# A change to a kernel

A Trainium2 kernel in raw Bass. Each change is traced through the code before it is run; then its result is given, and at the end why.

## The inputs

From the reference program:

~~~python
D_MODEL = 1024
BATCH = 1
SEQ = 128
DEPTH = 1
DEC_BATCH = 1
DEC_SEQ = 512
PAST_LEN = 128
GRID_W = 64
HEAD_DIM = 64
N_HEADS = 8
N_KV_HEADS = 2
ATTN_W = N_HEADS * HEAD_DIM
KV_W = N_KV_HEADS * HEAD_DIM
D_CONV = D_MODEL // 2
MIX_W = ATTN_W + D_CONV
IN_W = ATTN_W + 2 * KV_W + 2 * D_CONV
CONV_WIDTH = 31
CONV_PAD = CONV_WIDTH // 2
Q_BLOCK = 128
ROPE_THETA = 10000.0
ROPE_AXIS_DIM = HEAD_DIM // 2
N_EXPERTS = 16
CAPACITY_FACTOR = 2
D_FF_EXPERT = 1024
EPS = 1e-6
kernel_name = "hybrid_dit_gqa_conformer_ecmoe_step"
_drawn_inputs = setup_inputs
def setup_inputs(seed: int = 0) -> dict:
    key = jax.random.key(seed)
    ks = jax.random.split(key, 24)
    f32 = jnp.float32
    nrm = lambda k, s, sc: jax.random.normal(k, s, f32) * sc
    gain = lambda k, s: 1.0 + 0.05 * jax.random.normal(k, s, f32)
    return {
        "x_prompt": nrm(ks[0], (BATCH, SEQ, D_MODEL), 1.0),
        "x_sample": nrm(ks[1], (DEC_BATCH, DEC_SEQ, D_MODEL), 1.0),
        "c": nrm(ks[2], (DEC_BATCH, D_MODEL), 1.0),
        "c_ctx": nrm(ks[3], (D_MODEL,), 1.0),
        "cache_k": nrm(ks[4], (DEC_BATCH, DEPTH, PAST_LEN, N_KV_HEADS, HEAD_DIM), 1.0),
        "cache_v": nrm(ks[5], (DEC_BATCH, DEPTH, PAST_LEN, N_KV_HEADS, HEAD_DIM), 1.0),
        "w_mod": nrm(ks[6], (DEPTH, D_MODEL, 6 * D_MODEL), 0.5 * D_MODEL ** -0.5),
        "b_mod": nrm(ks[7], (DEPTH, 6 * D_MODEL), 0.01),
        "g_pre_mix": gain(ks[8], (DEPTH, D_MODEL)),
        "g_post_mix": gain(ks[9], (DEPTH, D_MODEL)),
        "g_pre_ffn": gain(ks[10], (DEPTH, D_MODEL)),
        "g_post_ffn": gain(ks[11], (DEPTH, D_MODEL)),
        "w_in": nrm(ks[12], (DEPTH, D_MODEL, IN_W), D_MODEL ** -0.5),
        "q_norm": gain(ks[13], (DEPTH, HEAD_DIM)),
        "k_norm": gain(ks[14], (DEPTH, HEAD_DIM)),
        "conv_w": nrm(ks[15], (DEPTH, CONV_WIDTH, D_CONV), CONV_WIDTH ** -0.5),
        "conv_b": nrm(ks[16], (DEPTH, D_CONV), 0.01),
        "conv_ln_g": gain(ks[17], (DEPTH, D_CONV)),
        "conv_ln_b": nrm(ks[18], (DEPTH, D_CONV), 0.01),
        "w_out": nrm(ks[19], (DEPTH, MIX_W, D_MODEL), MIX_W ** -0.5),
        "w_router": nrm(ks[20], (DEPTH, D_MODEL, N_EXPERTS), D_MODEL ** -0.5),
        "w_gate": nrm(ks[21], (DEPTH, N_EXPERTS, D_MODEL, D_FF_EXPERT), D_MODEL ** -0.5),
        "w_up": nrm(ks[22], (DEPTH, N_EXPERTS, D_MODEL, D_FF_EXPERT), D_MODEL ** -0.5),
        "w_down": nrm(ks[23], (DEPTH, N_EXPERTS, D_FF_EXPERT, D_MODEL), D_FF_EXPERT ** -0.5),
    }
def setup_inputs(seed=0):
    import zlib
    import numpy as np
    out = dict(_drawn_inputs(seed))
    spreads = {}
    factors = {'g_post_ffn': 3.901, 'q_norm': 8.0, 'conv_b': 2.798, 'conv_ln_b': 2.85}
    for name, (base, spread) in spreads.items():
        noise = np.random.default_rng([zlib.crc32(name.encode()), seed]).standard_normal(out[name].shape)
        drawn = base * np.exp(spread * noise) if base else spread * noise
        out[name] = __import__('jax').numpy.asarray(drawn.astype(out[name].dtype))
    for name, factor in factors.items():
        out[name] = (out[name] * factor).astype(out[name].dtype)
    return out
~~~

## The kernel

This version passes the check below. Parts that the changes do not touch are left out, as marked.

~~~python
import numpy as np
import concourse.bass as bass
import concourse.mybir as mybir
P = 128
D = 1024
KC = D // P
NLAT, NCTX = 512, 128
NTOK = NLAT + NCTX
LT = NLAT // P
NT = NTOK // P
HD, NH, NKV = 64, 8, 2
AW, KVW, DC = NH * HD, NKV * HD, 512
CC = DC // P
TAPS, PAD = 31, 15
NE, F = 16, 1024
CL, CP = 2 * NLAT // NE, 2 * NCTX // NE
CS = CL + CP
EPS = 1e-6
PRODS = 3
HALF = 512
MOD_CHUNKS = 6 * KC
RING = 8
# ... lines 23 to 28 stand in the diff
TILES = [4, 0, 1, 2, 3]
SCAT0 = 16 * NT
def tok(i):
    return slice(i * P, (i + 1) * P)
def ycols(i):
    return slice(CTX_Y, CTX_Y + P) if i == LT else slice(i * P, (i + 1) * P)
def build(nc, a, outs):
    F32, U32 = mybir.dt.float32, mybir.dt.uint32
    ALU, ACT, AX = mybir.AluOpType, mybir.ActivationFunctionType, mybir.AxisListType
    def sb(name, shape, dt=F32):
        return nc.alloc_sbuf_tensor(name, shape, dt)
    def sem(name):
        return nc.alloc_semaphore(name)
    ring = sb("ring", [P, RING, KC * HALF])
    scratch = ring[:, PRE:RING, :].rearrange("p s n -> p (s n)")
    xn = scratch[:, 0:NT * D].rearrange("p (t d) -> p t d", d=D)
    xjunk = scratch[:, NT * D:(NT + 1) * D]
# ... lines 46 to 48 left out
    prob = scratch[:, at:at + 2 * NTOK].rearrange("p (b n) -> p b n", n=NTOK); at += 2 * NTOK
    probT = scratch[:, at:at + 4 * NTOK].rearrange("p (b n) -> p b n", n=NTOK); at += 2 * NTOK
# ... lines 51 to 90 left out
    nmax = sb("nmax", [P, NT * NH])
    rsum = sb("rsum", [P, NT * NH])
    rinv = sb("rinv", [P, NT, NH])
    rt_max = sb("rt_max", [P, NT])
    rt_sum = sb("rt_sum", [P, NT])
    rt_inv = sb("rt_inv", [P, NT])
    rt_exp = sb("rt_exp", [P, 2, NE])
    aff = sb("aff", [P, 2, NE])
# ... lines 99 to 107 stand in the diff
    modrow_b = rows[:, :, 0:HALF]
    cos = rows[:, 0, 0:NT * HD].rearrange("p (t d) -> p t d", d=HD)
    sin = rows[:, 0, NT * HD:2 * NT * HD].rearrange("p (t d) -> p t d", d=HD)
    gain = rows[:, 1, 0:NTOK]
    kcache = rows[:, 0, 640:640 + KVW]
    prow = rows[:, 0, 768:768 + P]
    cw_rows = rows[:, 0, 896:896 + P]
    pick2 = rows[0:2, 1, 640:640 + 2 * P].rearrange("p (g n) -> p g n", n=P)
    wra = cond[:].rearrange("p k n -> p (k n)").rearrange("p (g k e) -> p g k e", g=2, e=NE)
# ... lines 117 to 133 stand in the diff
    PROWS = PCND + 2 * KC
    table = nc.dram_tensor("norm_rows", [NTOK, D], F32).ap()
    accum = nc.dram_tensor("expert_sum", [NTOK, D], F32).ap()
    y_prompt, y_sample, new_k, new_v = outs
    x_rows = [a["x_sample"][0, tok(i), :] for i in range(LT)] + [a["x_prompt"][0]]
    y_rows = [y_sample[0, tok(i), :] for i in range(LT)] + [y_prompt[0]]
    w_mod, w_in, w_out = a["w_mod"][0], a["w_in"][0], a["w_out"][0]
    def cols(w, c0, n):
        return w[:, c0:c0 + n].rearrange("(k p) n -> p k n", p=P)
    GT0 = AW + 2 * KVW + DC
    pre_units = ([cols(w_mod, n * HALF, HALF) for n in range(4)]
                 + [cols(w_in, GT0, DC), cols(w_in, AW + 2 * KVW, DC)]
                 + [cols(w_in, AW, 2 * KVW), cols(w_in, 0, AW)]
                 + [cols(w_mod, n * HALF, HALF) for n in range(4, 12)]
                 + [cols(w_out, n * HALF, HALF) for n in range(2)])
    U_GT, U_A, U_KV, U_Q, U_MOD, U_WO = 4, 5, 6, 7, 8, 16
# ... lines 150 to 156 stand in the diff
    x_in = [sem(f"x_in{i}") for i in range(NT)]
    params_in, cw_in, tab_in, wr_in, kc_in, vc_in = (
        sem(n) for n in ("params_in", "cw_in", "tab_in", "wr_in", "kc_in", "vc_in"))
    ident_in = sem("ident_in")
    consts = sem("consts")
    pT, pcols = sem("pT"), sem("pcols")
    cond_tanh, cond_ok = sem("cond_tanh"), sem("cond_ok")
    mod_mm, mod_ok, mod_raw = sem("mod_mm"), sem("mod_ok"), sem("mod_raw")
    ss_ok, rs_ok, xn_ok = sem("ss_ok"), sem("rs_ok"), sem("xn_ok")
    xT_mm, hT_act, hT_dve = sem("xT_mm"), sem("hT_act"), sem("hT_dve")
    glu_mm, gt_ok, glu_ok, pads = sem("glu_mm"), sem("gt_ok"), sem("glu_ok"), sem("pads")
    prod_ok, add_ok, modrow_ok, modrow_mm = sem("prod_ok"), sem("add_ok"), sem("modrow_ok"), sem("modrow_mm")
    rowsum_ok, rep_ok, rinvT_mm, rinvT_ok = sem("rowsum_ok"), sem("rep_ok"), sem("rinvT_mm"), sem("rinvT_ok")
    ln_ms, ln_rsT, wra_ok, shr_mm, shr_ok, rb_mm, rb_ok = (
        sem(n) for n in ("ln_ms", "ln_rsT", "wra_ok", "shr_mm", "shr_ok", "rb_mm", "rb_ok"))
    small_in = sem("small_in")
    conv_dve, conv_pool, pool_step = sem("conv_dve"), sem("conv_pool"), sem("pool_step")
    qkv_mm, qkv_cp, qk_sq, qk_ss, qk_rs, rope_ok = (
        sem(n) for n in ("qkv_mm", "qkv_cp", "qk_sq", "qk_ss", "qk_rs", "rope_ok"))
    gain_ok = sem("gain_ok")
    qkT_mm, qkT_cp = sem("qkT_mm"), sem("qkT_cp")
    g_mm, g_ok = sem("g_mm"), sem("g_ok")
    s_mm, max_ok, exp_ok, t_mm, pt_dve, pt_act, pv_mm = (
        sem(n) for n in ("s_mm", "max_ok", "exp_ok", "t_mm", "pt_dve", "pt_act", "pv_mm"))
    o_norm, ot_mm, ot_ok = sem("o_norm"), sem("ot_mm"), sem("ot_ok")
    ln_mm, ln_cen, ln_sq_ok, ln_rs_ok, ln_yn, ln_th, conv_ok = (
        sem(n) for n in ("ln_mm", "ln_cen", "ln_sq_ok", "ln_rs_ok", "ln_yn", "ln_th", "conv_ok"))
    out_mm, oss_ok, ors_ok, x1_ok, xss_ok, xrs_ok, xn2_ok = (
        sem(n) for n in ("out_mm", "oss_ok", "ors_ok", "x1_ok", "xss_ok", "xrs_ok", "xn2_ok"))
    table_in = [sem("table_in0"), sem("table_in1")]
    x2T_mm, h2_act, h2_dve, rt_mm, rt_mx, rt_ex, aff_ok, affT_mm, affT_ok = (
        sem(n) for n in ("x2T_mm", "h2_act", "h2_dve", "rt_mm", "rt_mx", "rt_ex", "aff_ok", "affT_mm", "affT_ok"))
    top_ok, topT_mm, slots_ok, picked = sem("top_ok"), sem("topT_mm"), sem("slots_ok"), sem("picked")
# ... lines 190 to 195 stand in the diff
    fin_in = [sem(f"fin_in{i}") for i in range(NT)]
    fss_ok, frs_ok, fin_ok, y_done, kv_done = (
        sem(n) for n in ("fss_ok", "frs_ok", "fin_ok", "y_done", "kv_done"))
    act_step, dve_step, zero_ok = sem("act_step"), sem("dve_step"), sem("zero_ok")
    def stepper(eng, s):
        count = [0]
        def step(ins):
            count[0] += 1
            ins.then_inc(s, 1)
            eng.wait_ge(s, count[0])
        return step
    heads = [(t, i, h) for t, i in enumerate(TILES) for h in range(NH)]
# ... lines 208 to 217 left out
    s_buf = {st: 2 * (k % 2) for k, st in enumerate(stages)}
# ... lines 219 to 222 left out
    def _(sp):
        sp.dma_start(prow[PCND:PCND + KC, :], a["c"][0].rearrange("(c p) -> c p", p=P)).then_inc(params_in, 16)
        sp.dma_start(prow[PCND + KC:PROWS, :], a["c_ctx"].rearrange("(c p) -> c p", p=P)).then_inc(params_in, 16)
        for r, name, n in ((PB_MOD, "b_mod", MOD_CHUNKS), (PG, "g_pre_mix", KC), (PG + KC, "g_post_mix", KC)):
            sp.dma_start(prow[r:r + n, :], a[name][0].rearrange("(c p) -> c p", p=P)).then_inc(params_in, 16)
        for n, src in enumerate(pre_units):
            if n == 2:
                for i in range(NT):
                    sp.dma_start(x[:, i, :], x_rows[i]).then_inc(x_in[i], 16)
# ... lines 232 to 248 stand in the diff
            sp.dma_start(fin[:, i, :], accum[tok(i), :]).then_inc(fin_in[i], 16)
        for i in range(NT):
            sp.wait_ge(fin_ok, i + 1)
            sp.dma_start(y_rows[i], fin[:, i, :]).then_inc(y_done, 16)
        sp.wait_ge(y_done, 16 * NT)
    @block.gpsimd
    def _(pool):
        step = stepper(pool, pool_step)
# ... lines 257 to 264 left out
        def root(n, src, dst, scale, ready, value, done):
            pool.wait_ge(ready, value)
            tmp = ms[:, n[0]:n[1]]
            step(nc.gpsimd.tensor_scalar(tmp, src, scale, EPS, ALU.mult, ALU.add))
            nc.gpsimd.tensor_tensor(dst, tmp, nhalf[:].to_broadcast([P, n[1] - n[0]]), ALU.pow).then_inc(done, 1)
# ... lines 270 to 277 left out
        def conv(n):
            for k in range(taps[0], min(TAPS, taps[0] + n)):
# ... lines 280 to 282 left out
                nc.gpsimd.tensor_tensor(y[:, CC - 1, :], y[:, CC - 1, :], taps_out[:, k % PRODS, :], ALU.add).then_inc(add_ok, 1)
# ... lines 284 to 293 left out
        pool.sem_inc(conv_pool, 1)
        for t in range(NT):
            if t == 3:
                pool.wait_ge(ln_ms, 1)
                nc.gpsimd.tensor_tensor(ln_rs[:], ln_m[:], nhalf[:].to_broadcast([P, NT]), ALU.pow).then_inc(ln_rs_ok, 1)
# ... lines 299 to 303 left out
            nc.gpsimd.tensor_copy(rinv_rep.rearrange("p (h d) -> p h d", d=HD),
                                  rinv[:, t, :].unsqueeze(2).to_broadcast([P, NH, HD])).then_inc(rep_ok, 1)
        for t in range(NT):
            for n, ready, done in ((NT + t, oss_ok, ors_ok), (2 * NT + t, xss_ok, xrs_ok)):
                pool.wait_ge(ready, 2 * (t + 1))
                step(nc.gpsimd.tensor_scalar(ms[:, n:n + 1], ss[:, n:n + 1], EPS, ss2[:, n:n + 1], ALU.add, ALU.add))
                nc.gpsimd.tensor_tensor(rs[:, n:n + 1], ms[:, n:n + 1], nhalf[:], ALU.pow).then_inc(done, 1)
        def gather(q, value, gvalue, first):
            pool.wait_ge(picked, value)
            if not first:
                pool.wait_ge(xgT_mm, gvalue)
            pool.sem_inc(pool_turn, 1)
            nc.gpsimd.indirect_dma_start(
                out=xg[0:CS, q % 2, :], out_offset=None, in_=table,
                in_offset=bass.IndirectOffsetOnAxis(ap=idx_of[q][:, :1], axis=0)).then_inc(gathered[q % 2], 16)
        pool.wait_ge(table_in[0], 16 * 3)
        pool.wait_ge(table_in[1], 16 * 2)
        gather(0, 1, 0, True)
        gather(1, 2, 0, True)
        def group(b, last):
            for q in range(GROUP):
                e = b * GROUP + q
# ... lines 326 to 332 stand in the diff
                    out=accum, out_offset=bass.IndirectOffsetOnAxis(ap=idx_of[q][:, :1], axis=0),
                    in_=ys[:, q % 2, :], in_offset=None, compute_op=ALU.add).then_inc(scattered, 16)
        with pool.Fori(0, NE // GROUP - 1) as b:
            group(b, False)
        group(NE // GROUP - 1, True)
        for i in range(NT):
            n = 3 * NT + i
            pool.wait_ge(fss_ok, i + 1)
            nc.gpsimd.tensor_scalar(ms[:, n:n + 1], ss[:, n:n + 1], 1.0 / D, EPS, ALU.mult, ALU.add).then_inc(pool_fin, 1)
# ... lines 342 to 344 left out
    def _(act):
        step = stepper(act, act_step)
# ... lines 347 to 357 left out
        for h in range(NH + NKV):
            src = a["q_norm" if h < NH else "k_norm"]
            act.dma_start(gain[:, h * HD:(h + 1) * HD], src[0:1, :].to_broadcast([P, HD])).then_inc(tab_in, 16)
        act.dma_start(wr[:], a["w_router"][0].rearrange("(k p) e -> p k e", p=P)).then_inc(wr_in, 16)
        act.wait_ge(pcols, 1)
        nc.scalar.activation(cond_t[:], pcol[:, PCND:PROWS], ACT.Tanh, scale=0.5).then_inc(cond_tanh, 1)
        for i in range(NT):
            act.wait_ge(x_in[i], 16)
            step(nc.scalar.activation(xjunk, x[:, i, :], ACT.Square, accum_out=ss[:, i:i + 1]))
            act.sem_inc(ss_ok, 1)
        def mod_rows(m, bank, dst):
# ... lines 369 to 371 left out
            nc.scalar.activation(dst[:, m % 2, :], ps[:, bank, :], ACT.Copy).then_inc(modrow_ok, 1)
# ... lines 373 to 376 left out
        for c in range(0, KC, 2):
            act.wait_ge(xT_mm, c + 1)
            nc.scalar.activation(big[:, c, 0:NLAT], ps[:, 4 + c % 4, :], ACT.Identity,
                                 scale=a1[:, c, 0:1], bias=mod[:, c, 0:1]).then_inc(hT_act, 1)
        act.wait_ge(xT_mm, KC + 1)
        for c in range(4):
            nc.scalar.activation(big[:, c, NLAT:NTOK], ps[:, 0, c * P:(c + 1) * P], ACT.Identity,
                                 scale=a1[:, c, 1:2], bias=mod[:, c, 1:2]).then_inc(hT_act, 1)
        for c in range(CC):
            act.wait_ge(glu_mm, c + 1)
            nc.scalar.activation(u[:, c, PAD:PAD + NLAT], ps[:, 4 + c, :], ACT.Tanh, scale=0.5).then_inc(gt_ok, 1)
            nc.scalar.activation(u[:, c, 2 * PAD + NLAT:CU - PAD], ps[:, c, 0:P], ACT.Tanh, scale=0.5).then_inc(gt_ok, 1)
# ... lines 389 to 392 left out
        def products(n):
            for k in range(taps[0], min(TAPS, taps[0] + n)):
# ... lines 395 to 397 left out
                else:
                    if k > PRODS:
                        act.wait_ge(add_ok, k - PRODS)
                    nc.scalar.activation(taps_out[:, k % PRODS, :], u[:, c3, k:k + CY], ACT.Copy,
                                         scale=cw[:, k, c3:c3 + 1]).then_inc(prod_ok, 1)
            taps[0] = min(TAPS, taps[0] + n)
        def copies(t):
# ... lines 405 to 411 left out
            nc.scalar.activation(qk[:, t % 2, 0:AW].rearrange("p (j g d) -> p g j d", g=2, d=HD),
                                 ps[:, 4 + t % 2, :].rearrange("p (g j d) -> p g j d", g=2, d=HD), ACT.Copy).then_inc(qkv_cp, 1)
            nc.scalar.activation(qk[:, t % 2, AW:NTOK], ps[:, 6 + t % 2, 0:KVW], ACT.Copy).then_inc(qkv_cp, 1)
            nc.scalar.activation(v[:, i if i < LT else NT, :], ps[:, 6 + t % 2, KVW:2 * KVW], ACT.Copy).then_inc(qkv_cp, 1)
# ... lines 416 to 419 left out
        def transposed(t):
            i = TILES[t]
            act.wait_ge(qkT_mm, 2 * (t + 1))
            nc.scalar.activation(qT[:, :, tok(i)], ps[:, t % 2, :].rearrange("p (j n) -> p j n", n=P), ACT.Copy).then_inc(qkT_cp, 1)
            at = NTOK if i == LT else i * P
            nc.scalar.activation(kT[:, at:at + P], ps[:, 2, 0:P], ACT.Copy).then_inc(qkT_cp, 1)
        for t in range(NT):
            products(4)
            copies(t)
            if t == 1:
                act.wait_ge(rope_ok, 1)
                act.dma_start(new_k[0, 0].rearrange("s h d -> s (h d)"), qk[:, 0, AW:NTOK]).then_inc(new_k_done, 16)
# ... lines 432 to 441 left out
        def g_out(base):
            for n in range(4):
                act.wait_ge(g_mm, base + n + 1)
                nc.scalar.activation(gtile[:, n // 2, (n % 2) * 512:(n % 2 + 1) * 512], ps[:, (4 if base == 0 else 2) + n, :],
                                     ACT.Copy).then_inc(g_ok, 1)
        act.wait_ge(modrow_mm, 8)
        g_out(0)
        def exp(n):
# ... lines 450 to 459 left out
            act.sem_inc(exp_ok, 1)
        def first_four(n):
# ... lines 462 to 467 left out
            nc.scalar.activation(probT[:, n % 4, 0:w], ps[:, 4, 0:w], ACT.Copy).then_inc(pt_act, 1)
        def sums_out(t):
# ... lines 470 to 472 left out
            nc.scalar.activation(rinvT, ps[:, 7, :], ACT.Copy).then_inc(rinvT_ok, 1)
        for n in range(NU + 4):
# ... lines 475 to 480 left out
            if n == LN_SQ_AT:
                act.wait_ge(ln_cen, 2)
                nc.scalar.activation(ln_sq[:, :, 0:NLAT], y[:, :, 0:NLAT], ACT.Square).then_inc(ln_sq_ok, 1)
                nc.scalar.activation(ln_sq[:, :, NLAT:NTOK], y[:, :, CTX_Y:CY], ACT.Square).then_inc(ln_sq_ok, 1)
            c = n - SILU_AT
            if 0 <= c < CC:
                act.wait_ge(ln_yn, 2)
                step(nc.scalar.activation(y[:, c, :], y[:, c, :], ACT.Identity, scale=lnc[:, 0, c:c + 1], bias=lnc[:, 1, c:c + 1]))
                nc.scalar.activation(ln_tanh[:, c, :], y[:, c, :], ACT.Tanh).then_inc(ln_th, 1)
# ... lines 490 to 495 left out
        def squares(t):
            for half in range(2):
                act.wait_ge(out_mm, 2 * t + half + 1)
# ... lines 499 to 504 left out
                step(nc.scalar.activation(rows[:, t % 2, half * HALF:(half + 1) * HALF], ps[:, 2 * (t % 2) + half, :],
                                          ACT.Square, scale=D ** -0.5, accum_out=dst))
                act.sem_inc(oss_ok, 1)
        def epilogue(t):
            i = TILES[t]
            n = 2 * NT + t
            for half in range(2):
                act.wait_ge(x1_ok, 2 * t + half + 1)
                dst = (ss, ss2)[half][:, n:n + 1]
                step(nc.scalar.activation(rows[:, t % 2, half * HALF:(half + 1) * HALF], x[:, i, half * HALF:(half + 1) * HALF],
                                          ACT.Square, scale=D ** -0.5, accum_out=dst))
                act.sem_inc(xss_ok, 1)
            act.wait_ge(x2T_mm, 2 * t + 1)
            nc.scalar.activation(big[:, 0:4, tok(i)], ps[:, 4, :].rearrange("p (c n) -> p c n", n=P), ACT.Copy).then_inc(h2_act, 1)
            act.wait_ge(xrs_ok, t + 1)
            nc.scalar.activation(rows[:, t % 2, :], x[:, i, :], ACT.Copy, scale=rs[:, n:n + 1]).then_inc(xn2_ok, 1)
            act.wait_ge(xn2_ok, t + 1)
            act.dma_start(table[tok(i), :], rows[:, t % 2, :]).then_inc(table_in[t % 2], 16)
            act.wait_ge(rt_mx, t + 1)
            step(nc.scalar.activation(rt_exp[:, t % 2, :], rlog[:, t % 2, :], ACT.Exp, bias=rt_max[:, t:t + 1],
                                      accum_out=rt_sum[:, t:t + 1]))
            act.sem_inc(rt_ex, 1)
        for t in range(NT):
# ... lines 528 to 546 stand in the diff
            if i >= 1:
                act.wait_ge(act_fin, i)
            nc.scalar.activation(rows[:, 0, :], fin[:, i, :], ACT.Square, accum_out=ss[:, n:n + 1]).then_inc(act_fin, 1)
            act.wait_ge(act_fin, i + 1)
            act.sem_inc(fss_ok, 1)
        act.wait_ge(kv_done, 16)
        act.wait_ge(new_k_done, 16)
    @block.tensor
    def _(pe):
        def used(ins, unit):
            ins.then_inc(units_used if unit >= NPRE - PRE else pre_used, 1)
        def wait_unit(n):
            pe.wait_ge(landed[n % PRE], 16 * (n // PRE + 1))
        def T(out, in_, k=P):
            return nc.tensor.transpose(out, in_, ident[0:k, 0:k])
        pe.wait_ge(ident_in, 16)
        pe.wait_ge(params_in, 16 * 10)
        T(ps[:, 0, 0:PROWS], prow[0:PROWS, :], PROWS).then_inc(pT, 1)
        pe.wait_ge(cw_in, 16)
        T(ps[:, 1, 0:TAPS * CC], cw_rows[0:TAPS * CC, :], TAPS * CC).then_inc(pT, 1)
        pe.wait_ge(kc_in, 16)
        T(ps[:, 3, 0:P], kcache[:]).then_inc(pT, 1)
        def modulate(n, bank):
            unit = n if n < 4 else U_MOD + n - 4
            wait_unit(unit)
# ... lines 572 to 577 left out
            pe.sem_inc(units_used if unit >= NPRE - PRE else pre_used, 1)
# ... lines 579 to 611 left out
        for m in range(2 * CC):
            unit = U_GT + m // CC
            wait_unit(unit)
# ... lines 615 to 622 left out
            if m % CC == CC - 1:
                pe.wait_ge(glu_mm, m + 1)
                pe.sem_inc(pre_used, 1)
# ... lines 626 to 666 left out
        def g_tiles(layer, bank, done):
            for n in range(4):
                g, half = n // 2, n % 2
# ... lines 670 to 733 left out
        def after(what):
# ... lines 735 to 788 left out
        def out_project(t):
# ... lines 790 to 794 left out
            for n in range(2):
                if t >= 2:
                    pe.wait_ge(x1_ok, 2 * (t - 2) + n + 1)
                unit = U_WO + n
                wait_unit(unit)
# ... lines 800 to 806 left out
                if t == NT - 1:
                    pe.wait_ge(out_mm, 2 * t + n + 1)
                    pe.sem_inc(units_used, 1 + n * (RING - PRE))
        def route(t):
            i = TILES[t]
            g = 1 if i == LT else 0
            for half in range(2):
                pe.wait_ge(x1_ok, 2 * t + half + 1)
                if t >= 1:
                    pe.wait_ge(h2_act if half == 0 else h2_dve, t)
# ... lines 817 to 826 left out
            for k in range(KC):
# ... lines 828 to 831 left out
                ins = nc.tensor.matmul(ps[:, 6, 0:NE], big[:, k, tok(i)], wra[:, g, k, :], start=(k == 0), stop=(k == KC - 1))
            ins.then_inc(rt_mm, 1)
        def transpose_aff(t):
# ... lines 835 to 839 left out
            T(ps[0:NE, 7, 0:P], aff[:, t % 2, :]).then_inc(affT_mm, 1)
# ... lines 841 to 843 left out
                route(t - 1)
                if t >= 2:
                    transpose_aff(t - 2)
        route(NT - 1)
        transpose_aff(NT - 2)
        transpose_aff(NT - 1)
        pe.wait_ge(h2_act, NT)
# ... lines 851 to 895 stand in the diff
    @block.vector
    def _(dve):
        V = nc.vector
        step = stepper(dve, dve_step)
        dve.wait_ge(pT, 1)
        V.tensor_copy(pcol[:, 0:PROWS], ps[:, 0, 0:PROWS]).then_inc(pcols, 1)
        dve.wait_ge(pT, 2)
        V.tensor_scalar(cw[:].rearrange("p t c -> p (t c)"), ps[:, 1, 0:TAPS * CC], 0.5, None, ALU.mult).then_inc(pcols, 1)
        dve.wait_ge(pT, 3)
        V.tensor_copy(kT[:, NLAT:NTOK], ps[:, 3, 0:P]).then_inc(pcols, 1)
        dve.wait_ge(pcols, 3)
        step(V.tensor_scalar(lnc[:, 0, :], pcol[:, PLG:PLG + CC], 0.5, None, ALU.mult))
        step(V.tensor_scalar(lnc[:, 1, :], pcol[:, PLB:PLB + CC], 0.5, None, ALU.mult))
        dve.sem_inc(pcols, 1)
        dve.wait_ge(cond_tanh, 1)
        step(V.scalar_tensor_tensor(cond_s[:], cond_t[:], 1.0, pcol[:, PCND:PROWS], ALU.add, ALU.mult))
        dve.wait_ge(consts, 2)
        V.tensor_scalar(cond[:, :, 0:2].rearrange("p k g -> p g k"), cond_s[:].rearrange("p (g k) -> p g k", g=2), 0.5, None,
                        ALU.mult).then_inc(cond_ok, 1)
        for i in range(NT):
            dve.wait_ge(rs_ok, i + 1)
            V.tensor_scalar(xn[:, i, :], x[:, i, :], rs[:, i:i + 1], None, ALU.mult).then_inc(xn_ok, 1)
# ... lines 918 to 922 left out
        dve.sem_inc(mod_ok, 1)
        dve.wait_ge(scattered, SCAT0)
        for c in range(1, KC, 2):
            dve.wait_ge(xT_mm, c + 1)
            V.tensor_scalar(big[:, c, 0:NLAT], ps[:, 4 + c % 4, :], a1[:, c, 0:1], mod[:, c, 0:1],
                            ALU.mult, ALU.add).then_inc(hT_dve, 1)
        dve.wait_ge(xT_mm, KC + 1)
        for c in range(4, KC):
            V.tensor_scalar(big[:, c, NLAT:NTOK], ps[:, 2, (c - 4) * P:(c - 3) * P], a1[:, c, 1:2], mod[:, c, 1:2],
                            ALU.mult, ALU.add).then_inc(hT_dve, 1)
        dve.wait_ge(tab_in, 16 * 12)
        step(V.tensor_scalar(gain[:, 0:AW], gain[:, 0:AW], HD ** -0.5, None, ALU.mult))
        for c in range(CC):
            dve.wait_ge(glu_mm, CC + c + 1)
            dve.wait_ge(gt_ok, 2 * (c + 1))
            for lo, hi, bank in ((PAD, PAD + NLAT, 4 + c), (2 * PAD + NLAT, CU - PAD, c)):
                V.scalar_tensor_tensor(u[:, c, lo:hi], u[:, c, lo:hi], 1.0, ps[:, bank, 0:hi - lo],
                                       ALU.add, ALU.mult).then_inc(glu_ok, 1)
# ... lines 941 to 944 left out
        def conv(n):
            for k in range(taps[0], min(TAPS, taps[0] + n)):
                for c in range(CC - 1):
                    if k == 0:
                        V.tensor_scalar(y[:, c, :], u[:, c, 0:CY], cw[:, 0, c:c + 1], pcol[:, PCB + c:PCB + c + 1],
                                        ALU.mult, ALU.add).then_inc(conv_dve_step, 1)
                    else:
                        dve.wait_ge(conv_dve_step, (CC - 1) * (k - 1) + c + 1)
                        V.scalar_tensor_tensor(y[:, c, :], u[:, c, k:k + CY], cw[:, k, c:c + 1], y[:, c, :],
                                               ALU.mult, ALU.add).then_inc(conv_dve_step, 1)
# ... lines 955 to 957 left out
        for t in range(NT):
            i = TILES[t]
            dve.wait_ge(qk_sq, t + 1)
            V.tensor_reduce(hss[:, t % 2, :], qk2.rearrange("p (h d) -> p h d", d=HD), AX.X, ALU.add).then_inc(qk_ss, 1)
# ... lines 962 to 970 left out
            for s in range(2):
                tab = sn[:, s].unsqueeze(1).to_broadcast([P, NHH, 2, 16])
                V.tensor_tensor(part[:, s], pair[:, 1 - s], tab, ALU.mult).then_inc(rope_half, 1)
# ... lines 974 to 976 left out
            V.tensor_tensor(cur, cur, rope_a, ALU.add).then_inc(rope_ok, 1)
# ... lines 978 to 980 left out
        dve.sem_inc(mod_ok, 1)
        dve.wait_ge(shr_mm, 1)
        V.tensor_copy(sh_rows[:], ps[0:2, 3, 64:64 + NE]).then_inc(shr_ok, 1)
        dve.wait_ge(rb_mm, 1)
        V.tensor_copy(rbias[:].rearrange("p g e -> p (g e)"), ps[:, 3, 128:128 + 2 * NE]).then_inc(rb_ok, 1)
# ... lines 986 to 1006 left out
        def between(what):
            s = s_buf[what]
            if what.startswith("mod"):
                m = int(what[3:])
                dve.wait_ge(modrow_mm, m + 1)
                V.tensor_tensor(mod[:, 4 * m:4 * m + 4, :], ps[:, s + 1, 0:8].rearrange("p (c n) -> p c n", n=2),
                                both(pcol[:, 4 * m:4 * m + 4]), ALU.add).then_inc(mod_raw, 1)
            elif what == "mean":
                dve.wait_ge(ln_mm, 1)
                V.tensor_tensor(y[:, :, 0:NLAT], y[:, :, 0:NLAT],
                                ps[:, s, :].unsqueeze(1).to_broadcast([P, CC, NLAT]), ALU.subtract).then_inc(ln_cen, 1)
                V.tensor_tensor(y[:, :, CTX_Y:CY], y[:, :, CTX_Y:CY],
                                ps[:, s + 1, 0:P].unsqueeze(1).to_broadcast([P, CC, NCTX]), ALU.subtract).then_inc(ln_cen, 1)
            elif what == "var":
                dve.wait_ge(ln_mm, 2)
                V.tensor_scalar(ln_m[:], ps[:, s, 0:NT], EPS, None, ALU.add).then_inc(ln_ms, 1)
            else:
                dve.wait_ge(ln_mm, 3)
                V.tensor_tensor(y[:, :, 0:NLAT], y[:, :, 0:NLAT],
                                ps[:, s, :].unsqueeze(1).to_broadcast([P, CC, NLAT]), ALU.mult).then_inc(ln_yn, 1)
                V.tensor_tensor(y[:, :, CTX_Y:CY], y[:, :, CTX_Y:CY],
                                ps[:, s + 1, 0:P].unsqueeze(1).to_broadcast([P, CC, NCTX]), ALU.mult).then_inc(ln_yn, 1)
        head_max(0)
        for n in range(NU + 3):
# ... lines 1031 to 1034 left out
            if n + 1 == CONV_AT[-1] + 1:
                conv(TAPS)
                dve.wait_ge(conv_dve_step, (CC - 1) * TAPS)
                dve.sem_inc(conv_dve, 1)
# ... lines 1039 to 1042 left out
            if n + 1 == GATE_AT:
                dve.wait_ge(ln_th, CC)
                V.scalar_tensor_tensor(y[:], ln_tanh, 1.0, y[:], ALU.add, ALU.mult).then_inc(conv_ok, 1)
# ... lines 1046 to 1051 left out
            if n == 17:
# ... lines 1053 to 1057 left out
                dve.sem_inc(wra_ok, 1)
        def epilogue(t):
# ... lines 1060 to 1064 left out
            for half in range(2):
                cs = slice(half * HALF, (half + 1) * HALF)
                step(V.scalar_tensor_tensor(rows[:, t % 2, cs], ps[:, 2 * (t % 2) + half, :], rs[:, NT + t:NT + t + 1],
                                            gtile[:, g, cs], ALU.mult, ALU.mult))
                V.tensor_tensor(x[:, i, cs], x[:, i, cs], rows[:, t % 2, cs], ALU.add).then_inc(x1_ok, 1)
        def h2(t):
# ... lines 1071 to 1085 left out
            V.tensor_scalar(aff[:, t % 2, :], rt_exp[:, t % 2, :], rt_inv[:, t:t + 1], None, ALU.mult).then_inc(aff_ok, 1)
        def aff_out(t):
            dve.wait_ge(affT_mm, t + 1)
            V.tensor_copy(affT[:, tok(TILES[t])], ps[0:NE, 7, 0:P]).then_inc(affT_ok, 1)
        def top(cols_, at, rounds, tiles):
            dve.wait_ge(affT_ok, tiles)
            w = affT[:, cols_]
            for r in range(rounds):
                o = slice(at + 8 * r, at + 8 * r + 8)
                step(V.max(topv[:, o], w))
                step(V.max_index(topi[:, o], topv[:, o], w))
                if r < rounds - 1:
                    step(V.match_replace(w, topv[:, o], w, -1.0))
        for t in range(NT):
            epilogue(t)
            h2(t)
            if t >= 1:
                aff_out(t - 1)
            if t == 2:
# ... lines 1105 to 1110 stand in the diff
        top(slice(0, NLAT), 0, CL // 8, NT)
# ... lines 1112 to 1156 stand in the diff
        for i in range(NT):
            n = 3 * NT + i
            dve.wait_ge(frs_ok, i + 1)
            V.scalar_tensor_tensor(fin[:, i, :], fin[:, i, :], rs[:, n:n + 1], gtile[:, 1 if i == LT else 0, :],
                                   ALU.mult, ALU.mult).then_inc(fin_mul, 1)
            dve.wait_ge(fin_mul, i + 1)
            V.tensor_tensor(fin[:, i, :], fin[:, i, :], x[:, i, :], ALU.add).then_inc(fin_ok, 1)
    block.__exit__(None, None, None)
_INS = ['x_prompt', 'x_sample', 'c', 'c_ctx', 'cache_k', 'cache_v', 'w_mod', 'b_mod', 'g_pre_mix', 'g_post_mix',
        'g_pre_ffn', 'g_post_ffn', 'w_in', 'q_norm', 'k_norm', 'conv_w', 'conv_b', 'conv_ln_g', 'conv_ln_b',
        'w_out', 'w_router', 'w_gate', 'w_up', 'w_down']
_OUTS = [(1, NCTX, D), (1, NLAT, D), (1, 1, NCTX, NKV, HD), (1, 1, NCTX, NKV, HD)]
def _constants():
    grid, half = 64, HD // 4
    freqs = (np.float32(10000.0) ** (-np.arange(half, dtype=np.float32) / np.float32(half))).astype(np.float32)
    pos = np.arange(NLAT)
    cos, sin = np.ones((NTOK, HD), np.float32), np.zeros((NTOK, HD), np.float32)
    for axis, p in enumerate((pos // grid, pos % grid)):
        ang = p.astype(np.float32)[:, None] * freqs[None, :]
        at = axis * 2 * half
        cos[:NLAT, at:at + half] = cos[:NLAT, at + half:at + 2 * half] = np.cos(ang)
# ... lines 1178 to 1190 left out
    for name, value in [(n, np.ascontiguousarray(inputs[n])) for n in _INS] + list(_constants().items()):
# ... lines 1192 to 1197 left out
~~~

## The check

Each version is built for the chip and then run in the instruction-level simulator with its race detector on. The run must end, and the outputs must be finite and agree with the reference within bounds. A version can fail by a data race, a semaphore race, a deadlock, NaN or inf, wrong values, a read of memory that it has not written, or a refusal by the build. The simulator fills memory that was never written with NaN and refuses most reads of bytes that still belong to an earlier tile.

## Change 1, to the kernel above

~~~diff
--- before.py
+++ after.py
@@ -23,6 +23,10 @@
 PRE = 6
 GROUP = 4
 UNITS = 6
+QR = 32
+GS = -(-CS // QR)
+CSP = GS * QR
+QN = D // (GS + 1)
 CU = PAD + NLAT + PAD + NCTX + PAD
 CY = NLAT + PAD + NCTX
 CTX_Y = NLAT + PAD
@@ -99,9 +103,9 @@
     topv = sb("topv", [NE, CS])
     topi = sb("topi", [NE, CS], U32)
     topf = sb("topf", [NE, CS])
-    gateT = sb("gateT", [CS, NE])
+    gate3 = sb("gate3", [P, GS, NE])
     idxT = sb("idxT", [CS, NE], U32)
-    gate_of = sb("gate_of", [CS, GROUP, 1])
+    gate_of = sb("gate_of", [P, GROUP, GS])
     idx_of = [sb(f"idx_of{i}", [CS, 1], U32) for i in range(GROUP)]
     affT = kT[0:NE, 0:NTOK]
     modrow_a = gtile[:, 0, :].rearrange("p (b n) -> p b n", n=HALF)
@@ -117,17 +121,22 @@
     qT = big[:, 0:4, :]
     attnT = big[:, 4:8, :]
     flat = big[:].rearrange("p c n -> p (c n)")
-    xT = [flat[:, i * 640:(i + 1) * 640].rearrange("p (c n) -> p c n", n=CS) for i in range(2)]
-    hid = [flat[:, (2 + i) * 640:(3 + i) * 640].rearrange("p (c n) -> p c n", n=CS) for i in range(2)]
-    tanh_g = flat[:, 4 * 640:5 * 640].rearrange("p (b n) -> p b n", b=2)
-    act_g = flat[:, 5 * 640:6 * 640].rearrange("p (b n) -> p b n", b=2)
-    a2x = flat[:, 6 * 640:7 * 640].rearrange("p (c n) -> p c n", n=CS)
-    sh2x = flat[:, 7 * 640:8 * 640].rearrange("p (c n) -> p c n", n=CS)
+    BUF = KC * CSP
+    xT = [flat[:, i * BUF:(i + 1) * BUF].rearrange("p (c n) -> p c n", n=CSP) for i in range(2)]
+    hid = flat[:, 2 * BUF:3 * BUF].rearrange("p (c n) -> p c n", n=CSP)
+    tanh_g = flat[:, 3 * BUF:3 * BUF + GS * QN]
+    act_g = flat[:, 4 * BUF:4 * BUF + GS * QN]
+    a2x = flat[:, 5 * BUF:5 * BUF + KC * CS].rearrange("p (c n) -> p c n", n=CS)
+    gq = flat[0:NE, 5 * BUF + KC * CS:5 * BUF + KC * CS + GS * P].rearrange("p (r n) -> p r n", n=P)
+    assert 5 * BUF + KC * CS + GS * P <= KC * NTOK
+    sh2x = v[:].rearrange("p t n -> p (t n)")[:, 0:KC * CS].rearrange("p (c n) -> p c n", n=CS)
     xg = rows
     yflat = y[:].rearrange("p c n -> p (c n)")
     ys = yflat[0:CS, 0:2 * D].rearrange("p (b n) -> p b n", n=D)
     fin = ring[:, 0:2, :].rearrange("p s n -> p (s n)")[:, 0:NT * D].rearrange("p (t d) -> p t d", d=D)
     ps = nc.alloc_psum_tensor("ps", [P, 8, 512], F32)
+    def two(bank):
+        return ps[:, bank:bank + 2, :].rearrange("p b n -> p (b n)")[:, 0:GS * QN]
     PB_MOD, PG = 0, MOD_CHUNKS
     PCB = PG + 4 * KC
     PLG, PLB, PCND = PCB + CC, PCB + 2 * CC, PCB + 3 * CC
@@ -150,7 +159,7 @@
     NPRE = len(pre_units)
     assert NPRE % PRE == 0
     def slot(s, n=HALF):
-        return ring[:, s, 0:KC * n].rearrange("p (k n) -> p k n", n=n)
+        return ring[:, s, 0:KC * (n if n < HALF else HALF)].rearrange("p (k n) -> p k n", n=n)
     landed = [sem(f"landed{s}") for s in range(RING)]
     pre_used = sem("pre_used")
     units_used = sem("units_used")
@@ -190,6 +199,7 @@
     gathered = [sem("gathered0"), sem("gathered1")]
     xgT_mm, xTe_ok, th_ok, hid_ok, ye_act, ye_dve = (
         sem(n) for n in ("xgT_mm", "xTe_ok", "th_ok", "hid_ok", "ye_act", "ye_dve"))
+    hidT_mm, hidc_act, hidc_dve, gate_at = (sem(n) for n in ("hidT_mm", "hidc_act", "hidc_dve", "gate_at"))
     mul_ok, silu_ok, conv_dve_step, rope_half, fin_mul, pool_fin, act_fin, new_k_done, pool_turn = (
         sem(n) for n in ("mul_ok", "silu_ok", "conv_dve_step", "rope_half", "fin_mul", "pool_fin", "act_fin", "new_k_done", "pool_turn"))
     scattered = sem("scattered")
@@ -232,17 +242,26 @@
             if n >= PRE:
                 sp.wait_ge(pre_used, n - PRE + 1)
             sp.dma_start(slot(n % PRE, src.shape[2]), src).then_inc(landed[n % PRE], 16)
-        def group(b):
+        def unit(j, w, e, half):
+            src = a[w][0, e].rearrange("(h k p) n -> h p k n", p=P, h=2)[half]
+            sp.dma_start(slot(j % RING, D), src).then_inc(landed[j % RING], 16)
+        for half in range(2):
+            sp.wait_ge(units_used, half + 1)
+            unit(half, "w_gate", 0, half)
+        def group(b, last):
             for q in range(GROUP):
                 e = b * GROUP + q
-                for n, (w, half) in enumerate((("w_gate", 0), ("w_up", 0), ("w_gate", 1), ("w_up", 1),
-                                               ("w_down", 0), ("w_down", 1))):
-                    j = UNITS * q + n
-                    sp.wait_ge(units_used, b * (GROUP * UNITS) + (j + 1))
-                    src = a[w][0, e].rearrange("(k p) n -> p k n", p=P)[:, :, half * HALF:(half + 1) * HALF]
-                    sp.dma_start(slot(j % RING), src).then_inc(landed[j % RING], 16)
-        with sp.Fori(0, NE // GROUP) as b:
-            group(b)
+                n = 2 + UNITS * q
+                for w, after in (("w_up", 0), ("w_gate", 1), ("w_down", 0)):
+                    if after and last and q == GROUP - 1:
+                        continue
+                    for half in range(2):
+                        sp.wait_ge(units_used, b * (GROUP * UNITS) + (n + 1))
+                        unit(n, w, e + after, half)
+                        n += 1
+        with sp.Fori(0, NE // GROUP - 1) as b:
+            group(b, False)
+        group(NE // GROUP - 1, True)
         sp.wait_ge(scattered, SCAT0 + 16 * NE)
         sp.wait_ge(units_used, RING + UNITS * NE)
         for i in range(NT):
@@ -326,7 +345,7 @@
                 if not (last and q >= 2):
                     gather((q + 2) % GROUP, e + 3, e + 1, False)
                 pool.wait_ge(ye_act, e + 2)
-                pool.wait_ge(ye_dve, e + 2)
+                pool.wait_ge(ye_dve, e * GS + 2 * GS)
                 pool.wait_ge(scattered, e * 16 + SCAT0)
                 pool.sem_inc(pool_turn, 1)
                 nc.gpsimd.indirect_dma_start(
@@ -528,19 +547,27 @@
             squares(t)
             epilogue(t)
         g_out(4)
-        def group(b):
+        nc_tanh = lambda: nc.scalar.activation(tanh_g, two(0), ACT.Tanh, scale=0.5).then_inc(th_ok, 1)
+        act.sem_inc(ye_act, 1)
+        act.wait_ge(units_used, RING + 2)
+        nc_tanh()
+        def group(b, last):
             for q in range(GROUP):
                 e = b * GROUP + q
-                for j in range(2):
-                    act.wait_ge(units_used, e * UNITS + (RING + 2 * j + 2))
-                    act.wait_ge(hid_ok, e * 2 + (j + 1))
-                    nc.scalar.activation(tanh_g[:, j, :], ps[:, 2 + 2 * j, 0:4 * CS], ACT.Tanh, scale=0.5).then_inc(th_ok, 1)
-                act.wait_ge(units_used, e * UNITS + (RING + 5))
+                end = last and q == GROUP - 1
+                act.wait_ge(hidT_mm, e + 1)
+                nc.scalar.activation(hid[:, 0:4, :], two(6).rearrange("p (b n) -> p b n", n=P)[:, 0:4, 0:CSP],
+                                     ACT.Copy).then_inc(hidc_act, 1)
+                if not end:
+                    act.wait_ge(units_used, e * UNITS + (RING + 6))
+                    act.wait_ge(silu_ok, e + 1)
+                    nc_tanh()
+                act.wait_ge(units_used, e * UNITS + (RING + (6 if end else 8)))
                 act.wait_ge(scattered, e * 16 + (SCAT0 - 16))
-                nc.scalar.activation(ys[:, q % 2, 0:512], ps[0:CS, 6, :], ACT.Copy, scale=gate_of[:, q, :]).then_inc(ye_act, 1)
-        act.sem_inc(ye_act, 1)
-        with act.Fori(0, NE // GROUP) as b:
-            group(b)
+                nc.scalar.activation(ys[:, q % 2, 0:GS * QN], two(4)[0:CS, :], ACT.Copy).then_inc(ye_act, 1)
+        with act.Fori(0, NE // GROUP - 1) as b:
+            group(b, False)
+        group(NE // GROUP - 1, True)
         for i in range(NT):
             act.wait_ge(fin_in[i], 16)
             n = 3 * NT + i
@@ -851,45 +878,62 @@
         pe.wait_ge(h2_dve, NT)
         g_tiles(1, 2, g_mm)
         pe.wait_ge(top_ok, 1)
-        T(ps[0:CS, 6, 0:NE], topv[:], NE).then_inc(topT_mm, 1)
         T(ps[0:CS, 7, 0:NE], topf[:], NE).then_inc(topT_mm, 1)
+        pe.wait_ge(top_ok, 2)
+        for r in range(GS):
+            ins = T(ps[:, 6, r * NE:(r + 1) * NE], gq[:, r, :], NE)
+        ins.then_inc(topT_mm, 1)
+        def product(x_, w, half, bank):
+            out = two(bank)
+            for k in range(4):
+                c = 4 * half + k
+                for qd, g, lo, n in ((3, 0, 0, QN), (0, 0, 0, 2 * QN), (1, 1, 0, 2 * QN), (3, 1, QN, QN), (2, 2, 0, 2 * QN),
+                                     (0, 0, 2 * QN, QN), (3, 2, 2 * QN, QN), (1, 1, 2 * QN, QN), (2, 2, 2 * QN, QN)):
+                    src = w[:, k, GS * QN:D] if qd == GS else w[:, k, lo:lo + n]
+                    ins = nc.tensor.matmul(out[qd * QR:(qd + 1) * QR, lo:lo + n], x_[:, c, g * QR:(g + 1) * QR], src,
+                                           start=(c == 0 and lo % HALF == 0), stop=(c == KC - 1 and not (qd == GS and lo == 0)))
+            ins.then_inc(units_used, 1)
         def transpose_x(q, value):
             pe.wait_ge(gathered[q % 2], value)
             for c in range(KC):
-                ins = T(ps[:, c // 4, (c % 4) * CS:(c % 4 + 1) * CS], xg[0:CS, q % 2, c * P:(c + 1) * P], CS)
+                ins = T(ps[:, 6 + c // 4, (c % 4) * CS:(c % 4 + 1) * CS], xg[0:CS, q % 2, c * P:(c + 1) * P], CS)
             ins.then_inc(xgT_mm, 1)
         pe.wait_ge(g_ok, 8)
         pe.wait_ge(slots_ok, 1)
         transpose_x(0, 16)
+        pe.wait_ge(xTe_ok, 2)
+        for half in range(2):
+            pe.wait_ge(landed[half], 16 * (NPRE // PRE + 1))
+            product(xT[0], slot(half, D), half, 0)
         def group(b, last):
             for q in range(GROUP):
                 e = b * GROUP + q
                 def unit(n):
-                    j = UNITS * q + n
+                    j = 2 + UNITS * q + n
                     uses = NPRE // PRE if j % RING < PRE else 0
                     pe.wait_ge(landed[j % RING], b * (16 * GROUP * UNITS // RING) + 16 * (uses + j // RING + 1))
-                    return slot(j % RING)
-                pe.wait_ge(xTe_ok, e * 2 + 2)
+                    return slot(j % RING, D)
+                end = last and q == GROUP - 1
+                product(xT[q % 2], unit(0), 0, 2)
+                if not end:
+                    transpose_x((q + 1) % GROUP, b * (16 * GROUP // 2) + 16 * ((q + 1) // 2 + 1))
+                product(xT[q % 2], unit(1), 1, 2)
+                if not end:
+                    pe.wait_ge(xTe_ok, e * 2 + 4)
+                    pe.wait_ge(silu_ok, e + 1)
+                    product(xT[(q + 1) % 2], unit(2), 0, 0)
+                pe.wait_ge(hid_ok, e * GS + GS)
+                for m in range(2 * GS):
+                    ins = T(ps[:, 6 + m // 4, (m % 4) * P:(m % 4 + 1) * P], act_g[:, m * P:(m + 1) * P])
+                ins.then_inc(hidT_mm, 1)
+                if not end:
+                    product(xT[(q + 1) % 2], unit(3), 1, 0)
+                pe.wait_ge(hidc_act, e + 1)
+                pe.wait_ge(hidc_dve, e * GS + GS)
+                pe.wait_ge(ye_act, e + 1)
+                pe.wait_ge(ye_dve, e * GS + GS)
                 for half in range(2):
-                    pe.wait_ge(hid_ok, e * 2 + (half + 1))
-                    for m in range(2):
-                        w = unit(2 * half + m)
-                        for f in range(4):
-                            for k in range(KC):
-                                ins = nc.tensor.matmul(ps[:, 2 + 2 * half + m, f * CS:(f + 1) * CS], w[:, k, f * P:(f + 1) * P],
-                                                       xT[q % 2][:, k, :], start=(k == 0), stop=(k == KC - 1))
-                        ins.then_inc(units_used, 1)
-                if not (last and q == GROUP - 1):
-                    transpose_x((q + 1) % GROUP, b * (16 * GROUP // 2) + 16 * ((q + 1) // 2 + 1))
-                for n in range(2):
-                    w = unit(4 + n)
-                    pe.wait_ge(ye_act if n == 0 else ye_dve, e + 1)
-                    for f in range(KC):
-                        if n == 0 and f % 4 == 0:
-                            pe.wait_ge(hid_ok, e * 2 + (3 + f // 4))
-                        ins = nc.tensor.matmul(ps[0:CS, 6 + n, :], hid[q % 2][:, f, :], w[:, f, :],
-                                               start=(f == 0), stop=(f == KC - 1))
-                    ins.then_inc(units_used, 1)
+                    product(hid, unit((2 if end else 4) + half), half, 4)
         with pe.Fori(0, NE // GROUP - 1) as b:
             group(b, False)
         group(NE // GROUP - 1, True)
@@ -1105,6 +1149,9 @@
                 top(slice(NLAT, NTOK), CL, CP // 8, 1)
         aff_out(NT - 1)
         dve.wait_ge(rt_mm, NT)
+        for buf in xT:
+            V.memset(buf[:, :, CS:CSP], 0.0)
+        V.memset(gq, 0.0)
         for dst, src in ((a2x, a2[:]), (sh2x, mod[:, 24:32, :])):
             step(V.tensor_copy(dst[:, :, 0:CL], src[:, :, 0:1].to_broadcast([P, KC, CL])))
             step(V.tensor_copy(dst[:, :, CL:CS], src[:, :, 1:2].to_broadcast([P, KC, CP])))
@@ -1112,45 +1159,70 @@
         step(V.tensor_copy(topf[:, 0:CL], topi[:, 0:CL]))
         step(V.tensor_scalar(topf[:, CL:CS], topi[:, CL:CS], float(NLAT), None, ALU.add))
         dve.sem_inc(top_ok, 1)
-        dve.wait_ge(topT_mm, 2)
-        step(V.tensor_copy(gateT[:], ps[0:CS, 6, 0:NE]))
+        step(V.tensor_copy(gq[:, :, 0:CS], topv[:].unsqueeze(1).to_broadcast([NE, GS, CS])))
+        for r in range(GS):
+            n = min(QR, CS - r * QR)
+            step(V.tensor_copy(gq[:, r, GS * QR:GS * QR + n], topv[:, r * QR:r * QR + n]))
+        dve.sem_inc(top_ok, 1)
+        dve.wait_ge(topT_mm, 1)
         step(V.tensor_copy(idxT[:], ps[0:CS, 7, 0:NE]))
-        def pick(e, q):
-            V.tensor_copy(gate_of[:, q, :], gateT[:, bass.ds(e, 1)])
+        def pick_tokens(e, q):
             V.tensor_copy(idx_of[q][:], idxT[:, bass.ds(e, 1)]).then_inc(picked, 1)
+        def pick_gates(e, q):
+            V.tensor_copy(gate_of[:, q, :].unsqueeze(2), gate3[:, :, bass.ds(e, 1)]).then_inc(gate_at, 1)
         def columns(q, value):
             dve.wait_ge(xgT_mm, value)
             for j in range(2):
-                src = ps[:, j, 0:4 * CS].rearrange("p (c n) -> p c n", n=CS)
-                V.tensor_tensor(xT[q % 2][:, 4 * j:4 * j + 4, :], src, a2x[:, 4 * j:4 * j + 4, :], ALU.mult).then_inc(mul_ok, 1)
+                src = ps[:, 6 + j, 0:4 * CS].rearrange("p (c n) -> p c n", n=CS)
+                V.tensor_tensor(xT[q % 2][:, 4 * j:4 * j + 4, 0:CS], src, a2x[:, 4 * j:4 * j + 4, :], ALU.mult).then_inc(mul_ok, 1)
             for j in range(2):
                 dve.wait_ge(mul_ok, value * 2 + (j - 1))
-                V.tensor_tensor(xT[q % 2][:, 4 * j:4 * j + 4, :], xT[q % 2][:, 4 * j:4 * j + 4, :],
+                V.tensor_tensor(xT[q % 2][:, 4 * j:4 * j + 4, 0:CS], xT[q % 2][:, 4 * j:4 * j + 4, 0:CS],
                                 sh2x[:, 4 * j:4 * j + 4, :], ALU.add).then_inc(xTe_ok, 1)
+        pick_tokens(0, 0)
+        pick_tokens(1, 1)
+        dve.wait_ge(topT_mm, 2)
+        step(V.tensor_scalar(gate3[:].rearrange("p r e -> p (r e)"), ps[:, 6, 0:GS * NE], 0.5, None, ALU.mult))
         dve.sem_inc(slots_ok, 1)
-        pick(0, 0)
-        pick(1, 1)
-        dve.sem_inc(hid_ok, 2)
-        dve.sem_inc(ye_dve, 1)
+        pick_gates(0, 0)
+        pick_gates(1, 1)
+        dve.sem_inc(ye_dve, GS)
         columns(0, 1)
+        def silu(value):
+            dve.wait_ge(th_ok, value)
+            V.scalar_tensor_tensor(act_g, tanh_g, 1.0, two(0), ALU.add, ALU.mult).then_inc(silu_ok, 1)
+        silu(1)
         def group(b, last):
             for q in range(GROUP):
                 e = b * GROUP + q
+                end = last and q == GROUP - 1
                 if not (last and q >= 2):
                     dve.wait_ge(scattered, e * 16 + (SCAT0 - 16))
-                    pick(e + 2, (q + 2) % GROUP)
-                for j in range(2):
-                    dve.wait_ge(th_ok, e * 2 + (j + 1))
-                    V.scalar_tensor_tensor(act_g[:, j, :], tanh_g[:, j, :], 1.0, ps[:, 2 + 2 * j, 0:4 * CS],
-                                           ALU.add, ALU.mult).then_inc(silu_ok, 1)
-                    dve.wait_ge(silu_ok, e * 2 + (j + 1))
-                    V.scalar_tensor_tensor(hid[q % 2][:, 4 * j:4 * j + 4, :].rearrange("p c n -> p (c n)"), act_g[:, j, :], 0.5,
-                                           ps[:, 3 + 2 * j, 0:4 * CS], ALU.mult, ALU.mult).then_inc(hid_ok, 1)
-                if not (last and q == GROUP - 1):
+                    pick_tokens(e + 2, (q + 2) % GROUP)
+                    pick_gates(e + 2, (q + 2) % GROUP)
+                if not end:
                     columns((q + 1) % GROUP, e + 2)
-                dve.wait_ge(units_used, e * UNITS + (RING + 6))
+                dve.wait_ge(units_used, e * UNITS + (RING + 4))
+                dve.wait_ge(silu_ok, e + 1)
+                dve.wait_ge(gate_at, e + 1)
+                for r in range(GS):
+                    cs = slice(r * QN, (r + 1) * QN)
+                    V.scalar_tensor_tensor(act_g[:, cs], act_g[:, cs], gate_of[:, q, r:r + 1], two(2)[:, cs],
+                                           ALU.mult, ALU.mult).then_inc(hid_ok, 1)
+                dve.wait_ge(hidT_mm, e + 1)
+                hp = two(6).rearrange("p (b n) -> p b n", n=P)
+                V.tensor_copy(hid[:, 4:6, :], hp[:, 4:6, 0:CSP]).then_inc(hidc_dve, 1)
+                V.tensor_copy(hid[:, 6:8, 0:2 * QR].rearrange("p h (r t) -> p r h t", r=2),
+                              hp[:, 0:4, CSP:P].rearrange("p (r h) t -> p r h t", r=2)).then_inc(hidc_dve, 1)
+                V.tensor_copy(hid[:, 6:8, 2 * QR:CSP], hp[:, 4:6, CSP:P]).then_inc(hidc_dve, 1)
+                if not end:
+                    silu(e + 2)
+                dve.wait_ge(units_used, e * UNITS + (RING + (6 if end else 8)))
                 dve.wait_ge(scattered, e * 16 + (SCAT0 - 16))
-                V.tensor_scalar(ys[:, q % 2, 512:1024], ps[0:CS, 7, :], gate_of[:, q, :], None, ALU.mult).then_inc(ye_dve, 1)
+                for r in range(GS):
+                    n = min(QR, CS - r * QR)
+                    V.tensor_copy(ys[r * QR:r * QR + n, q % 2, GS * QN:D],
+                                  two(4)[GS * QR:GS * QR + n, r * QN:(r + 1) * QN]).then_inc(ye_dve, 1)
         with dve.Fori(0, NE // GROUP - 1) as b:
             group(b, False)
         group(NE // GROUP - 1, True)
~~~

### Trace

1. Hunks in order.
- Constants: CS=80, so GS=3, CSP=96, QN=256.
- `gate3` [128,3,16] and `gate_of` [128,4,3] replace `gateT`.
- `flat` is recut with BUF=768; `gq` is new; `sh2x` moves into `v`; `two(bank)` spans 768 columns over two banks.
- `slot` accepts n=D.
- New semaphores `hidT_mm`, `hidc_act`, `hidc_dve`, `gate_at`.
- SP: new unit order, last group peeled.
- Pool: new `ye_dve` count.
- ACT: tanh of banks 0-1, `hid` copy from bank 6, `ys` copy from banks 4-5.
- PE: `gq` transposes (bank 6), `product`, token and `act_g` transposes (banks 6-7).
- DVE: two memsets, `gq` fill, gate multiply, `hid` and `ys` copies.

2. Space. `xT` takes 0:1536, `hid` 1536:2304, `tanh_g` 2304:3072, `act_g` 3072:3840, `a2x` 3840:4480, `gq` 4480:4864; 4864 ≤ 5120 satisfies the assert. `slot(s, D)` is 4096 elements as [128,4,1024], matching `src`. The declaration of `v` is left out; it is indexed at `NT` with 128 columns, so 640 columns fit and stop short of `v[:, NT, :]`. The memsets follow `dve.wait_ge(rt_mm, NT)`, which covers the router's reads of `big`.

3. Do the matmul flags accumulate correctly? At c=0, `start` is set where `lo % HALF == 0`. In the first bank, (3,0,0) starts quadrant 3; (0,0,0), (1,1,0) and (2,2,0) start their own quadrants with N=512. (3,1,256) has no start. The Trainium skill, "PSUM — Partial Sum Buffer", states that a start clears the bits of the whole bank in the quadrants written, so this matmul overwrites on disjoint columns. In the second bank each quadrant gets one start at lo=512. Output partitions begin at 0, 32, 64, 96, and no output crosses a bank. All 128 × 768 values are written. Tokens 80:96 are zero through `V.memset(buf[:, :, CS:CSP], 0.0)`.

4. Layout. Quadrant 3, columns r·256, holds features 768:1024 of token group r. `gq[:, r, 96:96+n]` carries that group's gates (n = 32, 32, 16) and `gq[:, :, 0:CS]` all 80 gates, the rest zero from `V.memset(gq, 0.0)`, with waited steps on later DVE instructions in between. The 0.5 of the SiLU is now in `gate3`. Transposed block m gives chunk m in columns 0:96, and chunk 6+m%2 of group m//2 in columns 96:128. That agrees with `"p (r h) t -> p r h t"` and with the third copy for group 2. All of `hid` is written. `ys[:, :, 768:1024]` comes from partitions 96 onward, group by group. The arithmetic holds.

5. Weight ring. SP loads j=0,1 (gate of expert 0), then per expert up, next gate, down: j=2..7, up to j=25 at q=3. PE consumes `unit(0)` to `unit(5)` in that order. Slot 0 is expected at 64 (prologue), then 80, 96, 112 for j=8, 16, 24; at b=1, j=8 the formula gives 48+80=128, the next landing. The last expert uses j=20..23 on both sides. The total is 2+6·16−2=96, so `RING + UNITS * NE` = 104 is reached.

6. `units_used` waits. The count is 8 after the pre-units and 10 after the first gate, which is ACT's `RING + 2`. For e=0, up ends at 12 (DVE `RING + 4`), the next gate at 14 (ACT `RING + 6`), down at 16 (`RING + 8`). For e=7 these are 54, 56, 58. For e=15, up ends at 102 and down at 90+14=104. Every value matches.

7. Reuse of banks and buffers.
- Banks 0-1: the next gate waits `silu_ok ≥ e+1`, which itself follows `th_ok`.
- Banks 2-3: up of e+1 follows `pe.wait_ge(hid_ok, e * GS + GS)`.
- Banks 4-5: `ye_act ≥ e+1` and `ye_dve ≥ 3e+3`, with initial increments 1 and 3; the pool's 3e+6 is the count after expert e.
- Banks 6-7: the first token transpose follows `slots_ok`, raised after the `idxT` and `gate3` reads. The `act_g` transposes follow `xTe_ok ≥ 2e+4`; the next token transpose follows `hidc_act` and `hidc_dve`.
- `act_g`: `silu(e+2)` comes after `dve.wait_ge(hidT_mm, e + 1)`. `tanh_g` is guarded by `silu_ok ≥ e+1`.
- `hid`: rewritten after `hidT_mm ≥ e+2`, a transpose issued behind the down matmuls of e; matmuls complete in program order.
- `idx_of[(q+2)%4]` belonged to expert e−2, whose scatter is counted by `e * 16 + (SCAT0 - 16)`.
The removed `hid_ok` pre-increment goes together with the waits that needed it.

8. A cycle? At e=0 PE's `transpose_x(1)` needs gather 1, which needs `picked ≥ 2`, given in the prologue. At e=1 PE needs gather 2, issued by the pool before its `ye` waits with `picked ≥ 3` and `xgT_mm ≥ 1`. At e=2 DVE needs scatter 0, which needs the down product of expert 0, its `ys` copies and gather 2, all earlier work. No wait depends on later work.

9. Readers of the `act_g` transposes. Blocks 0-3 lie in bank 6, blocks 4-5 in bank 7. ACT runs `act.wait_ge(hidT_mm, e + 1)` and then reads `two(6)...[:, 0:4, 0:CSP]`: bank 6, all 128 partitions, 384 values each. DVE runs `dve.wait_ge(hidT_mm, e + 1)`, copies `hp[:, 4:6, 0:CSP]` from bank 7, and then reads `hp[:, 0:4, CSP:P]`: bank 6, all 128 partitions. Is the DVE read ordered against the ACT read? DVE never waits on `hidc_act`, ACT never waits on `hidc_dve`; only PE waits on both. The same increment releases both engines, and DVE has just one 192-column copy ahead of its bank 6 read. The Trainium skill, "PSUM — Partial Sum Buffer", states that two engines on one bank and quadrant collide, read against read included, even on disjoint columns. All four quadrants of bank 6 are shared with nothing between the reads, first at e=0 and again for every expert. The removed code kept ACT on bank 6 and DVE on bank 7.

10. Readers of the down product. ACT reads `two(4)[0:CS, :]`, quadrants 0-2 of banks 4-5. DVE reads partitions 96 onward, quadrant 3, of the same banks, unordered. Different quadrants of one bank are allowed together, so this pair is legal at quadrant granularity; it would also come later than step 9.

11. Operand legality. The DVE and ACT additions take at most one PSUM input each. Their SBUF inputs and pointer scalars start at partition 0. The `ys` copies move at most 32 partitions from start 96 to starts 0, 32, 64 with a single input. GpSimd gains no PSUM operand. Whether the builder objects to the uneven `stop` flags, the Trainium skill does not say; it states only that the last-matmul flag has no effect on hardware.

12. Weighing. Counts, layout and initialisation close. The one open fault is the unordered pair of reads of bank 6 by ACT and DVE after `hidT_mm`, missing an order on every schedule and met at expert 0. The remaining doubt is whether the detector reports two reads of disjoint columns. The forecast is a PSUM bank conflict, reported as a data race.

Verdict before the run: it fails with a data race (chance of passing: 27 in 100).

### Result

The version failed with a data race.

~~~text
PsumBankConflict: PSUM bank conflict (core 0): Activation READ(ps) and the earlier DVE READ(ps) both use PSUM bank 6, partitions 0-31, and nothing orders them: the earlier instruction is DVE instruction #372 and engine Activation is only synchronized with DVE instructions through #370.
Prior Instruction I-5903 : DVE TensorCopy out=[dt.float32@big_set+2112:[[5120, 128], [32, 2], [96, 2], [1, 32]]] in=[dt.float32@ps_set+3168:[[4096, 128], [128, 4], [1, 32]]]  update:S[hidc_dve]++1
Current Instruction I-1436 : ACT Activation wait:S[hidT_mm]>=R[Activation_tmp_1433] out=[dt.float32@big_set+1536:[[5120, 128], [1, 384]]] in=[dt.float32@ps_set+3072:[[4096, 128], [128, 4], [1, 96]], 0, 1, 0] func=ActivationFunctionType.Copy  update:S[hidc_act]++1
~~~

## Trying a fix

Step 9 found this fault: DVE #372, `S[hidc_dve]++1`, and ACT I-1436, `S[hidT_mm]`, read bank 6 with no order. The second DVE copy of `hid` has to wait for `hidc_act`; the bank 7 copy can stay ahead of that wait. Step 10's pair uses different quadrants.

~~~diff
--- before.py
+++ after.py
@@ -1213,4 +1213,5 @@
                 hp = two(6).rearrange("p (b n) -> p b n", n=P)
                 V.tensor_copy(hid[:, 4:6, :], hp[:, 4:6, 0:CSP]).then_inc(hidc_dve, 1)
+                dve.wait_ge(hidc_act, e + 1)
                 V.tensor_copy(hid[:, 6:8, 0:2 * QR].rearrange("p h (r t) -> p r h t", r=2),
                               hp[:, 0:4, CSP:P].rearrange("p (r h) t -> p r h t", r=2)).then_inc(hidc_dve, 1)
~~~

`hidc_act` reaches e+1 when the ACT copy of expert e completes, so DVE reads bank 6 only afterwards. The next ACT copy follows PE's wait on `hidc_dve`, which orders both the banks and the next increment. No cycle arises, because that ACT copy waits only on `hidT_mm` and on ACT work already due. The remaining risk is a second fault that the first hid, in the uneven `stop` flags or the shared banks 4-5; both look legal. Chance of passing: 83 in 100.

The patched version passed the check.

The run confirms that the wait on `hidc_act` orders the two reads, and that no second fault in the `stop` flags or banks 4-5 stops this check; the patched version was not run on a chip. The patch cures the fault. It gives up the overlap of the ACT copy with the DVE reads behind the wait. One of those, the third copy, reads bank 7 and could stand ahead of it. The printed code shows no other place to mend.

## Why change 1 failed

The rule stands in the Trainium skill, "PSUM — Partial Sum Buffer": two engines may not access one bank and quadrant together, read against read and disjoint columns included. Before the change the reads of the down product were split by bank: ACT read bank 6 and DVE bank 7.

A chip would likely be harmed too: by that page, overlapping reads end the run with status 1004 and mostly return wrong data. One increment releases both engines, so overlap is likely (not run on a chip).

The trace in hindsight. Step 9 decided it and named the pair that the message reports. The result settles the doubt of step 12: the detector reports two reads of disjoint columns in one bank. The patched version leaves the quadrant-split reads of step 10 and the `stop` flags of step 11 unchanged, so checker and builder accept them. Their acceptance alone settles nothing about the chip, but the same page reports that accesses to different quadrants of one bank ran clean there. The message does not name the expert, so "first at e=0" is likely but unconfirmed. Step 2 inferred the shape of `v` from its indexing, the declaration being left out, and the starting count of 8 in step 6 leans partly on left-out lines.

To carry over. When the evacuation of a PSUM result is split between ScalarE and VectorE behind one semaphore, map each read to its bank and quadrant. Disjoint columns of one bank and quadrant still need an order between the two engines, by a direct wait or through a third engine, or a single engine for that bank and quadrant. The same holds for any two of TensorE, ScalarE and VectorE, writes included.
